# A change to a kernel

A Trainium2 kernel in raw Bass. Each change is traced through the code before it is run; then its result is given, and at the end why.

## The inputs

From the reference program:

~~~python
D_MODEL = 2048
BATCH = 1
SEQ = 256
DEPTH = 1
CHUNK = 64
Q_BLOCK = 2 * CHUNK
MIX_WIDTH = D_MODEL
ATTN_WIDTH = MIX_WIDTH // 2
ATTN_HEADS = 8
ATTN_HEAD_DIM = ATTN_WIDTH // ATTN_HEADS
LRU_WIDTH = MIX_WIDTH - ATTN_WIDTH
LRU_BLOCKS = 8
LRU_BLOCK_DIM = LRU_WIDTH // LRU_BLOCKS
CONV_WIDTH = 4
LRU_C = 8.0
OFF_Q = 0
OFF_K = OFF_Q + ATTN_WIDTH
OFF_V = OFF_K + ATTN_WIDTH
OFF_F = OFF_V + ATTN_WIDTH
OFF_LX = OFF_F + ATTN_HEADS
OFF_LY = OFF_LX + LRU_WIDTH
IN_COLS = OFF_LY + LRU_WIDTH
PEER_HEADS = 8
PEER_N_KEYS = 128
PEER_N_EXPERTS = PEER_N_KEYS * PEER_N_KEYS
PEER_QUERY_DIM = 256
PEER_HALF = PEER_QUERY_DIM // 2
PEER_TOPK = 16
PEER_TOKEN_BLOCK = 128
N_ADA = 6
EPS = 1e-6
DEPTH_2 = 2
N_A = DEPTH_2 // 2
N_B = DEPTH_2 - N_A
SSM_WIDTH = D_MODEL
SSM_GROUP = 16
SSM_GROUPS = SSM_WIDTH // SSM_GROUP
SSM_STATE = 64
N_HEADS = 16
N_KV = 4
HPG = N_HEADS // N_KV
HEAD_DIM = D_MODEL // N_HEADS
ATT_WIDTH = N_HEADS * HEAD_DIM
N_BRANCH = 3
CMP_LEN = 32
CMP_STRIDE = 16
def setup_inputs(seed=0):
    out = dict(first_inputs(seed))
    for name, value in second_inputs(seed + 1).items():
        if name != "x":
            out[name + "_2"] = value
    return out
def setup_inputs(seed=0):
    import zlib
    import numpy as np
    out = dict(_drawn_inputs(seed))
    spreads = {}
    factors = {'conv_b': 3.9,
     'lru_b_a': 8.0,
     'lru_b_x': 8.0,
     'g_attn_out': 2.811,
     'norm_g_2': 8.0,
     'mod_b_2': 8.0,
     'ssm_lam_re_2': 8.0,
     'ssm_b_re_2': 2.834,
     'ssm_b_im_2': 2.784,
     'ssm_c_re_2': 2.868,
     'ssm_c_im_2': 2.815,
     'ssm_b_glu_2': 8.0,
     'kv_norm_g_2': 8.0,
     'kv_mod_b_2': 8.0,
     'cmp_pe_2': 23.472,
     'cmp_b1_2': 39.889,
     'cmp_b2_2': 64.0,
     'final_norm_g_2': 8.179}
    for name, (base, spread) in spreads.items():
        noise = np.random.default_rng([zlib.crc32(name.encode()), seed]).standard_normal(out[name].shape)
        drawn = base * np.exp(spread * noise) if base else spread * noise
        out[name] = __import__('jax').numpy.asarray(drawn.astype(out[name].dtype))
    for name, factor in factors.items():
        out[name] = (out[name] * factor).astype(out[name].dtype)
    return out
~~~

## The kernel

This version passes the check below. Parts that the changes do not touch are left out, as marked.

~~~python
import concourse.bass as bass
from concourse import mybir
from contextlib import ExitStack
import numpy as np
F32 = mybir.dt.float32
F32R = mybir.dt.float32r
BF16 = mybir.dt.bfloat16
U32 = mybir.dt.uint32
I32 = mybir.dt.int32
ALU = mybir.AluOpType
ACT = mybir.ActivationFunctionType
AX = mybir.AxisListType.X
P = 128
T = 256
D = 2048
KT = D // P
# ... lines 17 to 61 left out
    before = list(BANK_USES)[:list(BANK_USES).index(stage)]
    return 1 + sum(BANK_USES[b][m % 4 // 2] for b in before) + m // 4 + 1
def use_of(stage, i, pos):
    return CHUNK0[stage] // R + (STAGES[stage][0] // R) * i + pos // R
VEC = [("b_ada", 96), ("b_mod2", 128), ("g_mix", 16), ("g_ffn", 16),
       ("g_final", 16), ("g_merge", 16), ("g_l0", 16), ("g_l1", 16), ("g_kv", 16), ("g_final2", 16),
       ("conv_w", 32), ("conv_b", 8), ("lru_b_a", 8), ("lru_b_x", 8), ("lru_lambda", 8), ("ssm_d", 16),
       ("b_glu", 16), ("cmp_b1", 2), ("cmp_b2", 2), ("cmp_pe", 64), ("lam_re", 64), ("lam_im", 64), ("c_col", 16)]
VOFF = {}
for _name, _n in VEC:
    VOFF[_name] = sum(n for m, n in VEC if m in VOFF)
NVEC = sum(n for _, n in VEC)
def build(nc, a):
    ctx = ExitStack()
    with ctx:
        def sb(name, shape, dt=F32):
            return ctx.enter_context(nc.sbuf_tensor(name, shape, dt))
        def sem(name):
# ... lines 80 to 90 stand in the diff
        hots = ExitStack()
        with hots:
            hotA = hots.enter_context(nc.sbuf_tensor("hotA", [P, 4, 8, P], F32))
            hotB = hots.enter_context(nc.sbuf_tensor("hotB", [P, 4, 8, P], F32))
        experts = ExitStack()
        with experts:
            Ghi = experts.enter_context(nc.sbuf_tensor("Ghi", [P, 8, T], F32R))
            Glo = experts.enter_context(nc.sbuf_tensor("Glo", [P, 8, T], F32R))
            vhi = experts.enter_context(nc.sbuf_tensor("vhi", [P, 2, 2, 512], F32R))
            vlo = experts.enter_context(nc.sbuf_tensor("vlo", [P, 2, 2, 512], F32R))
            y = experts.enter_context(nc.sbuf_tensor("y", [P, 2, D], F32))
        Hhi = sb("Hhi", [P, KT, T], F32R)
        Hlo = sb("Hlo", [P, KT, T], F32R)
        whi = sb("whi", [P, 2, 8, P], F32R)
        wlo = sb("wlo", [P, 2, 8, P], F32R)
        early_g = y[:, 0, 0:4 * T].rearrange("p (a b) -> p a b", a=4)
        vec = sb("vec", [P, NVEC])
        mod_ab = sb("mod_ab", [P, 2, 224])
        mod = mod_ab[:, 0]
        sums = sb("sums", [P, R, 2])
        head_sums = sb("head_sums", [P, 2, 3])
        gain = sb("gain", [P, 5, KT])
        cond = sb("cond", [P, D])
        cst = sb("cst", [P, 2])
        ident = sb("ident", [P, P])
        ones = sb("ones", [P, T])
        iota_t = sb("iota_t", [P, T])
        cmp_neg = sb("cmp_neg", [P, 2, NCMP])
        cmp_one = sb("cmp_one", [P, 2, NCMP])
        in16 = sb("in16", [P, 8])
        par16 = sb("par16", [P, 2])
        in64 = sb("in64", [P, 2])
        neg64 = sb("neg64", [P, 2])
        ident16 = sb("ident16", [P, P], BF16)
        causal16 = sb("causal16", [P, P], BF16)
        iota16b = sb("iota16b", [P, P], BF16)
# ... lines 127 to 141 stand in the diff
        WB = ctx.enter_context(nc.psum_tensor("work_b", [P, 512], F32))
        WC = ctx.enter_context(nc.psum_tensor("work_c", [P, 512], F32))
        WD = ctx.enter_context(nc.psum_tensor("work_d", [P, 512], F32))
        def V(name, n=None):
            o = VOFF[name]
            return vec[:, o:o + (n or dict(VEC)[name])]
        class Region:
            def __init__(self, at=0):
                self.at = at
            def __call__(self, *shape, parts=P, dt=None):
                n = int(np.prod(shape))
                v = arena[0:parts, self.at:self.at + n]
                self.at += n
                assert self.at <= NA, self.at
                if dt is not None:
                    v = v.bitcast(dt)
                if len(shape) == 1:
                    return v
                names = "abcdef"[:len(shape)]
                return v.rearrange(f"p ({' '.join(names)}) -> p {' '.join(names)}",
                                   **{k: s for k, s in zip(names[1:], shape[1:])})
        r = Region()
# ... lines 164 to 169 left out
        PT = r(3, P)
        xc, rg, ig, ut, at_, t1, t2, gx = [r(T) for _ in range(8)]
        gate_w = r(2, P)
        w_f = Region(18568)(KT, 8)
        rowmax, rowsum, rowrec = r(2), r(2), r(2)
        sp8, lam_t = r(2, 8), r(3, 8)
        fl = r(6, T, parts=8)
        cm = r(2, T, parts=8)
        SQ = Region(14472)(KT, T)
        itmp = Region(14472)(T, dt=I32)
        SQ2 = Region()(KT, T)
        rstd1 = hotA[:, 0, 0:2, :].rearrange("p a b -> p (a b)")
        b_f = sb("b_f", [8, 1])
        r = Region()
        cols = r(2, T)
        weight = var[:, 0]
        peer_sums = sd[:, 0, 0:16].rearrange("p (a b) -> p a b", a=2)
# ... lines 187 to 197 stand in the diff
        Qp = r(2, T)
        S4 = r(4, P)
        v1f, v2f = r(TOPK), r(TOPK)
        i1u, i2u = r(TOPK, dt=U32), r(TOPK, dt=U32)
        i1f, i2f = r(TOPK), r(TOPK)
        cand = r(TOPK, TOPK)
        vs = r(TOPK)
        ic, ich, icl = r(TOPK, dt=U32), r(TOPK, dt=U32), r(TOPK, dt=U32)
        chf, clf = r(TOPK), r(TOPK)
        hot1, hot2 = r(TOPK, TOPK), r(TOPK, TOPK)
        picked = r(3, 2, HEADS, TOPK)
        pmax, psum_, prec = r(2, HEADS), r(2, HEADS), r(2, HEADS)
        r = Region()
        Y = r(KT, T)
        SZ = r(KT, T)
        BB = r(2, KT, 64)
        theta = r(PAIRS + 4)
        mag = r(PAIRS)
        disc = arena[:, 2 * KT * T:r.at]
        CC = r(2, PAIRS, 16)
        ssm_at = r.at
# ... lines 219 to 228 left out
        r = Region()
# ... lines 230 to 233 left out
        disc_in = arena[:, 0:r.at]
        pe_ = [r(PAIRS) for _ in range(3)]
        e = [r(KT, 64) for _ in range(3)]
        assert r.at <= 2 * KT * T
        r = Region(ssm_at - 2 * PAIRS * 16)
        e += [r(KT, 64) for _ in range(4)]
        assert r.at <= 14472
        r = Region()
# ... lines 242 to 247 left out
        nsa_at = r.at
        W1 = [r(CMP_L, P), H[:].rearrange("p a b -> p (a b)").rearrange("p (a b) -> p a b", b=P)]
# ... lines 250 to 252 left out
        r = Region(nsa_at)
# ... lines 254 to 261 left out
        SZn = H[:, 0:6, :].rearrange("p (a b) c -> p a b c", a=2)
# ... lines 263 to 266 left out
        bank_free = [sem(f"bank{i}_free") for i in range(4)]
# ... lines 268 to 270 left out
        vec_loaded = [sem(f"vec{i}_loaded") for i in range(2)]
        vec_free = [sem(f"vec{i}_free") for i in range(2)]
        prep_loaded = [sem(f"prep{i}_loaded") for i in range(2)]
        early_stored = [sem(f"early{i}_stored") for i in range(4)]
        stage_end = sem("stage_end")
        params = sem("params_loaded")
        vec_in = sem("vec_in")
        x_loaded = sem("x_loaded")
        S = {}
        def s(name):
            if name not in S:
                S[name] = sem(name)
            return S[name]
        for name in ("consts_ready cond_ready prod_ready biased merged_scaled "
                     "disc_e disc_saved c_col_ready scale_in_psum scale_row scale_col lam_ready cond_loaded disc_loaded w1b_used "
                     "squares_ready scaled_squares sums_ready var_ready sd_ready scaled_ready f_in_psum f_ready "
                     "log1p_ready gatew_loaded qk_ready vt_ready cm_ready scores_ready negmax_ready "
# ... lines 288 to 294 stand in the diff
                     "sn_in_psum negmax2 exps2 probs2 ptn_in_psum ptn_ready on_in_psum sz_ready combined "
                     "out_ready stored").split():
            s(name)
        block = ctx.enter_context(nc.Block())
        def meet(eng, state):
            eng.drain().then_inc(stage_end, 1)
            state[0] += 4
            eng.wait_ge(stage_end, state[0])
        GRANTED = dict(pe=('gates_in_psum', 's_in_psum', 'on_in_psum'), act=('attn_ready', 'pt_ready', 'lru_u_ready'),
                       dve=('lru_done', 's_ready', 'g_ready', 'combined'))
        NORMS = dict(mix=0, merged=1, ffn=2, final=3, l0=4, l1=5, final2=6)
        def loaded(eng, stage, i, pos):
            eng.wait_ge(slot_loaded[pos % R], 16 * (use_of(stage, i, pos) + 1))
        LATE = dict(ssm_out=0, kv=16, nsa=40, w_o=104)
        def half_of(stage, c, half):
            return 2 * (LATE[stage] + c) + half
        def late_product(eng, stage, c):
            eng.wait_ge(s("half_done"), half_of(stage, c, 1) + 3)
# ... lines 313 to 318 left out
        def _(sp):
# ... lines 320 to 323 left out
            def plain(stage, src, at=0):
                body, n = STAGES[stage][0:2]
                with sp.Fori(0, n) as i:
                    for pos in range(body):
                        load(stage, i, pos, src[at + body * i + pos])
# ... lines 329 to 366 left out
            sp.wait_ge(s("g_ready"), 33)
# ... lines 368 to 391 left out
            for j in range(4):
                sp.wait_ge(s("out_ready"), 4 * j + 4)
                sp.dma_start(a["out"][:, 4 * j:4 * j + 4, :], SQ[:, 4 * j:4 * j + 4, :]).then_inc(s("stored"), 16)
            sp.wait_ge(s("stored"), 64)
        @block.tensor
        def _(pe):
            mm = nc.tensor.matmul
            met = [0]
            uses = [0, 0, 0, 0]
            def gemm(stage, i, pos, out, bank, need=None, rhs=H, halves=(0, 1)):
                if need is not None:
                    pe.wait_ge(bank_free[bank], need + 1)
                if 0 in halves:
                    loaded(pe, stage, i, pos)
                for half in halves:
                    for k in range(8 * half, 8 * half + 8):
                        last = mm(out, ring[:, pos % R, k, :], rhs[:, k, :], start=(k == 0), stop=(k == KT - 1))
# ... lines 409 to 432 stand in the diff
                for half in halves:
                    n = half_of(stage, c, half)
                    pe.wait_ge(s("whi_ready"), n + 1)
                    for k in range(8):
                        kk = 8 * half + k
                        if rows is not None:
                            pe.wait_ge(s("h_ready"), rows + kk + 1)
                        mm(out, whi[:, half, k, :], Hhi[:, kk, :], start=(kk == 0), stop=False)
                        mm(out, whi[:, half, k, :], Hlo[:, kk, :], start=False, stop=False)
                    pe.wait_ge(s("wlo_ready"), n + 1)
                    for k in range(8):
                        kk = 8 * half + k
                        last = mm(out, wlo[:, half, k, :], Hhi[:, kk, :], start=False, stop=(kk == KT - 1))
                        if half == 1 and k == 0:
                            last.then_inc(slot_free[pos % R], 1)
                    last.then_inc(s("half_done"), 1)
            def gemm_rows(stage, i, g, db, hf, before, part=0):
                pos = AT[stage, "peer_v", 8 * g + 2 * db + hf] if stage == "early" else 8 + 2 * db + hf
                pair = banks[2 * (db % 2):2 * (db % 2) + 2]
                if hf == 0:
                    for th in range(2):
                        b = 2 * (db % 2) + th
                        pe.wait_ge(bank_free[b], uses[b] + before + db // 2 + 1)
                for half in range(2):
                    q = (16 * g if stage == "early" else 80 + 32 * i) + 4 * db + 2 * hf + half
                    pe.wait_ge(s("vhi_ready"), q + 1)
                    for th in range(2):
                        tok = slice(P * th, P * th + P)
                        for k in range(2):
                            n = 4 * hf + 2 * half + k
                            if db == 0 and th == 0:
                                pe.wait_ge(s("g_ready"), 8 * g + n + 2)
                            mm(pair[th][:], G_hi[part][:, n, tok], vhi[:, half, k, :], start=(n == 0), stop=False)
                            mm(pair[th][:], G_lo[part][:, n, tok], vhi[:, half, k, :], start=False, stop=False)
                    pe.wait_ge(s("vlo_ready"), q + 1)
# ... lines 468 to 474 left out
                    last.then_inc(s("v_used"), 1)
# ... lines 476 to 498 left out
            def plain(stage, rhs=H):
# ... lines 500 to 523 left out
            for b in range(4):
                pe.wait_ge(s("scale_row"), b + 1)
                for j in range(4 * b, 4 * b + 4):
                    last = mm(WB[:, j:j + 1], scale_row[:, j, :], ones[0:1, 0:1], start=True, stop=True)
# ... lines 528 to 530 left out
            for k in range(KT):
                last = mm(WB[0:8, 0:T], w_f[:, k, :], H[:, k, :], start=(k == 0), stop=(k == KT - 1))
# ... lines 533 to 620 left out
            def spread_tokens(u):
                h = u % 4
                pe.wait_ge(s("hot_ready"), u + 1)
                for m in (2 * u, 2 * u + 1):
                    pe.wait_ge(s("spread_copied"), m + 1)
                    bank = (WA, WB, WC)[m % 3]
                    for j in range(4):
                        last = mm(bank[:, P * j:P * j + P], hotA[:, h, 4 * (m % 2) + j, :], hotB[:, h, 4 * (m % 2) + j, :],
                                  start=True, stop=True)
                    last.then_inc(s("hot_used"), 1)
# ... lines 631 to 642 left out
            pe.wait_ge(s("flo_ready"), 4)
# ... lines 644 to 651 left out
            pe.wait_ge(s("y_done"), 1)
            for k in range(KT):
                pe.wait_ge(bank_free[k % 4], uses[k % 4] + k // 4 + 1)
                for th in range(2):
                    last = nc.tensor.transpose(banks[k % 4][:, P * th:P * th + P], y[:, th, P * k:P * k + P], ident[:])
                last.then_inc(s("y_turned"), 1)
# ... lines 658 to 724 left out
            pe.sem_inc(s("half_done"), 2)
            for g in range(16):
                gemm_split("ssm_out", 0, 3 * (g // 2) + g % 2, g, banks[g % 4][:, 0:T], g % 4, uses[g % 4] + g // 4,
                           rows=0 if g == 0 else None)
# ... lines 729 to 732 left out
            for c in range(24):
                gemm_split("kv", c // 8, c % 8, c, banks[c % 4][:, 0:T], c % 4, uses[c % 4] + c // 4,
                           rows=KT if c == 0 else None)
# ... lines 736 to 767 left out
            for k in range(KT):
                pe.wait_ge(s("h_ready"), 2 * KT + k + 1)
# ... lines 770 to 827 left out
            for c in range(16):
                gemm_split("w_o", c // 8, c % 8, c, banks[c % 4][:, 0:T], c % 4, uses[c % 4] + c // 4,
                           rows=3 * KT if c == 0 else None)
# ... lines 831 to 835 left out
        def _(act):
            A = nc.scalar.activation
            met = [0]
            def vec_sum(i, pos, n, col, half):
                act.wait_ge(s("prod_ready"), 2 * (8 * i + n) + half + 1)
                w = ring[:, pos % R, 8 * half:8 * half + 8, :].rearrange("p k n -> p (k n)")
                A(w, w, ACT.Copy, accum_out=mod_ab[:, half, bass.ds(col, 1)])
                if half == 1:
                    act.drain().then_inc(slot_free[pos % R], 1)
            def high(stage, i, pos, c, halves=(0, 1)):
                if 0 in halves:
                    loaded(act, stage, i, pos)
                for half in halves:
                    act.wait_ge(s("half_done"), half_of(stage, c, half) + 1)
                    A(whi[:, half], ring[:, pos % R, 8 * half:8 * half + 8, :], ACT.Copy).then_inc(s("whi_ready"), 1)
            def norm_high(call, bias):
                for k in range(KT):
                    act.wait_ge(s("scaled_ready"), KT * call + k + 1)
                    A(Hhi[:, k, :], SQ[:, k, :], ACT.Identity, bias=bias[:, k:k + 1]).then_inc(s("hhi_ready"), 1)
# ... lines 855 to 857 left out
            def new_squares(stage, p):
                for m in range(*PIECES[p]):
                    act.wait_ge(bank_free[m % 4], tile_done(stage, m))
# ... lines 861 to 866 left out
            def norm_bias(call, bias):
                for k in range(KT):
                    act.wait_ge(s("scaled_ready"), KT * call + k + 1)
                    A(H[:, k, :], SQ[:, k, :], ACT.Identity, bias=bias[:, k:k + 1]).then_inc(s("biased"), 1)
            for name in GRANTED["act"]:
                act.sem_inc(s(name), 1)
            for b in range(4):
                act.sem_inc(bank_free[b], 1)
# ... lines 875 to 888 left out
            for b in range(4):
                act.wait_ge(s("scale_in_psum"), b + 1)
                A(scale_row[:, 4 * b:4 * b + 4, :], banks[b][0:1, :].rearrange("p (a b) -> p a b", a=4), ACT.Copy)\
                    .then_inc(s("scale_row"), 1)
# ... lines 893 to 906 left out
            with act.Fori(0, HEADS) as i:
                product(act, "heads", i, 3)
                A(Qh, banks[0][:, 0:T], ACT.Copy, scale=SCALE)
                A(Kh, banks[0][:, T:2 * T], ACT.Copy).then_inc(bank_free[0], 1)
# ... lines 911 to 924 left out
                A(VTh, banks[1][:, 0:T], ACT.Copy)
                act.drain().then_inc(s("vt_ready"), 1)
                act.wait_ge(s("vrows_in_psum"), i + 1)
                A(Vr.rearrange("p a b -> p (a b)"), banks[1][:, T:2 * T], ACT.Copy).then_inc(s("vrows_ready"), 1)
                act.drain().then_inc(bank_free[1], 1)
                act.wait_ge(s("pt_in_psum"), i + 1)
                A(PT.rearrange("p a b -> p (a b)"), WB[:, 0:3 * P], ACT.Copy).then_inc(s("pt_ready"), 1)
# ... lines 932 to 935 left out
                A(LY, banks[3][:, 0:T], ACT.Gelu_apprx_tanh).then_inc(bank_free[3], 1)
                act.drain().then_inc(s("ly_ready"), 1)
                act.wait_ge(s("attn_in_psum"), i + 1)
                A(M[:, bass.ds(i, 1), :], WA[:, 0:T], ACT.Copy).then_inc(s("attn_ready"), 1)
# ... lines 940 to 947 left out
            act.dma_start(disc_in, a["disc_in"]).then_inc(s("ssm_loaded"), 16)
            act.wait_ge(s("ssm_loaded"), 16)
            A(pst, pst, ACT.Exp)
            A(bst_, bst_, ACT.Exp)
            act.drain().then_inc(s("disc_a"), 1)
            act.wait_ge(s("disc_b"), 1)
# ... lines 954 to 959 left out
            act.drain().then_inc(s("disc_c"), 1)
            act.wait_ge(s("disc_done"), 1)
# ... lines 962 to 969 left out
            def early_hidden(stage, i, pos, n, buf, use, bank):
                product(act, stage, i, pos)
                act.wait_ge(early_stored[buf], 16 * (use + 1))
                A(early_g[:, buf, :], banks[bank][:, 0:T], ACT.Gelu_apprx_tanh).then_inc(bank_free[bank], 1)
                act.drain().then_inc(s("early_gelu"), 1)
                act.wait_ge(s("early_gelu"), n + 1)
                act.dma_start(a["early_n"][n], early_g[:, buf, :]).then_inc(early_stored[buf], 16)
            with act.Fori(0, 2) as i:
                for h in range(4):
                    n = 4 * i + h
                    act.wait_ge(s("s_in_psum"), n + 1)
                    for half in range(2):
                        product(act, "topk", i, 5 * h + half)
                        A(Qp[:, half, :], banks[half][:, 0:T], ACT.Copy).then_inc(bank_free[half], 1)
# ... lines 984 to 993 left out
            for w in range(3):
                A((cols[:, 0, :], cols[:, 1, :], weight)[w], (WA, WB, WC)[w][:, 0:T], ACT.Copy)
            meet(act, met)
            act.dma_start(cond[:], a["c2"].broadcast_to([P, D])).then_inc(s("cond_loaded"), 16)
            act.sem_inc(s("spread_copied"), 3)
# ... lines 999 to 1002 left out
            def copy_tokens(m):
                act.wait_ge(s("hot_used"), m + 1)
# ... lines 1005 to 1007 left out
                A(spread[:, block % 2, :, 4 * (m % 16):4 * (m % 16) + 4],
                  (WA, WB, WC)[m % 3][:].rearrange("p (t j) -> p j t", j=P), ACT.Copy).then_inc(s("spread_copied"), 1)
                if m % 16 == 15:
                    act.drain().then_inc(s("block_copied"), 1)
                    act.wait_ge(s("block_copied"), block + 1)
# ... lines 1013 to 1017 left out
            def early_high(g, n):
                act.wait_ge(s("weighed"), 8 * g + n + 1)
                A(G_hi[g % 2][:, n, :], hid[:, g % 2, n, :], ACT.Copy).then_inc(s("ghi_ready"), 1)
            def v_high(stage, i, q, half, pos):
                if half == 0:
                    loaded(act, stage, i, pos)
                act.wait_ge(s("v_used"), q + half + 1)
                A(vhi[:, half], v_half(pos, half), ACT.Copy).then_inc(s("vhi_ready"), 1)
# ... lines 1026 to 1041 left out
            for b in range(4):
                act.wait_ge(early_stored[b], 16 * 9)
            for g in range(4):
                for j in range(8):
                    for half in range(2):
                        if g + j > 0:
                            v_high("early", 0, 16 * g + 2 * j, half, AT["early", "peer_v", 8 * g + j])
                    if g < 3:
                        early_high(g + 1, j)
                    if j == 1 and g < 2:
                        act.wait_ge(s("g_ready"), 8 * g + 9)
                        load_prep(g + 2)
                    if g == 2 and j % 2 == 1:
                        m = j // 2
                        A(Fhi[:, 4 * m:4 * m + 4, :], H[:, 4 * m:4 * m + 4, :], ACT.Copy).then_inc(s("fhi_ready"), 1)
            with act.Fori(0, 12) as i:
                act.dma_start(Wg[:, 0].rearrange("p a b c -> p a (b c)"), a["dense"][i + 4]).then_inc(prep_loaded[0], 16)
# ... lines 1059 to 1065 stand in the diff
                    A(Ghi[:, n, :], GL[:, n % 2, :], ACT.Copy).then_inc(s("ghi_ready"), 1)
                def half_high(c, half):
                    v_high("peer", i, 64 + 32 * i + 2 * c, half, c)
                for half in range(2):
                    half_high(0, half)
                for n in range(8):
                    for half in range(2):
                        half_high(n + 1, half)
                    gelu(n)
                    if n > 0:
                        gelu_high(n - 1)
                gelu_high(7)
                for c in range(9, 16):
                    for half in range(2):
                        half_high(c, half)
            for p, (lo, hi) in enumerate(PIECES):
                new_squares("turn", p)
                if p == 0:
                    act.dma_start(disc, a["disc"]).then_inc(s("disc_loaded"), 16)
                    act.dma_start(CC, a["ssm_c"]).then_inc(s("disc_loaded"), 16)
                for k in range(lo, hi):
                    A(SQ2[:, k, :], x[:, k, :], ACT.Square, scale=V("g_final")[:, k:k + 1]).then_inc(s("scaled_squares"), 1)
            norm_sqrt("final")
            norm_sqrt("l0")
            norm_bias(2, mod[:, 96:112])
            act.wait_ge(s("disc_loaded"), 32)
            meet(act, met)
            def table(duo, par, n, free):
                act.wait_ge(s("frac_ready"), n + 1)
                if free is not None:
# ... lines 1096 to 1101 left out
            def u_out(i, t):
                product(act, "ssm", i, 2 * t)
                act.wait_ge(s("y_read"), 2 * i + t + 1)
                A(Us[:, t % 2, :], banks[2 * t % 4][:, 0:T], ACT.Copy).then_inc(bank_free[2 * t % 4], 1)
                act.drain().then_inc(s("u_ready"), 1)
            def ssm_tile(i, t, first=False, last=False):
# ... lines 1108 to 1114 left out
                A(SZ[:, bass.ds(tile, 1), :], banks[b][:, 0:T], ACT.Silu).then_inc(bank_free[b], 1)
# ... lines 1116 to 1124 left out
            for j in range(4):
                A(Y[:, 4 * j:4 * j + 4, :], Y[:, 4 * j:4 * j + 4, :], ACT.Gelu_apprx_tanh).then_inc(s("y_gelu"), 1)
            for g in range(16):
                product(act, "glu", 0, GLU_W[g])
                act.wait_ge(s("glu_free"), g + 1)
                A(glt[:, g % 2, :], banks[g % 4][:, 0:T], ACT.Sigmoid,
                  bias=V("b_glu")[:, g:g + 1]).then_inc(bank_free[g % 4], 1)
                act.drain().then_inc(s("sig_ready"), 1)
                if g > 0:
                    act.wait_ge(s("sz_made"), g)
                    A(Hhi[:, g - 1, :], SZ[:, g - 1, :], ACT.Copy).then_inc(s("hhi_ready"), 1)
                if g == 14:
                    high("ssm_out", 0, 0, 0)
            act.wait_ge(s("sz_made"), 16)
            A(Hhi[:, 15, :], SZ[:, 15, :], ACT.Copy).then_inc(s("hhi_ready"), 1)
# ... lines 1140 to 1151 left out
            for c in range(25):
                if 0 < c < 24:
                    high("kv", c // 8, c % 8, c)
                if c > 0:
                    late_product(act, "kv", c - 1)
                    A(KVT[:, c - 1, :], banks[(c - 1) % 4][:, 0:T], ACT.Copy).then_inc(bank_free[(c - 1) % 4], 1)
                    act.drain().then_inc(s("kv_ready"), 1)
            for g in range(KV):
                act.wait_ge(s("vr_in_psum"), g + 1)
                A(VR[:, g].rearrange("p a b c -> p (a b c)"), (WA, WB)[g % 2][:], ACT.Copy).then_inc(s("vr_ready"), 1)
            norm_high(4, mod[:, 144:160])
            for b in range(2):
                act.wait_ge(s("b1e_ready"), 1)
                A(GC, WC[:, 64 * b:64 * b + KV * NCMP], ACT.Gelu_apprx_tanh, bias=b1e[:, b:b + 1])\
# ... lines 1166 to 1171 left out
            A(VCr[0:NCMP].rearrange("p a b -> p (a b)"), WA[0:NCMP, :], ACT.Copy)
# ... lines 1173 to 1175 left out
            def nsa_group(g, last=False):
                def q_out(hh):
                    late_product(act, "nsa", 16 * g + hh)
                    A(Qg[:, hh, :], banks[hh][:, 0:T], ACT.Copy, scale=SCALE).then_inc(bank_free[hh], 1)
                    act.drain().then_inc(s("q_ready2"), 1)
                def z_silu(hh, br):
                    c = 4 + 3 * hh + br
                    late_product(act, "nsa", 16 * g + c)
                    A(SZn[:, hh % 2, br, :], banks[c % 4][:, 0:T], ACT.Silu).then_inc(bank_free[c % 4], 1)
# ... lines 1185 to 1195 left out
                for hh in range(HPG):
# ... lines 1197 to 1215 left out
                    for br in range(2):
                        A(PTn[:, br].rearrange("p a b -> p (a b)"), (WA, WB)[br][:, 0:3 * P], ACT.Copy)
                    A(PTc[0:NCMP].rearrange("p a b -> p (a b)"), WC[0:NCMP, 0:T], ACT.Copy)
# ... lines 1219 to 1234 left out
            for j in range(8):
                A(Hhi[:, 2 * j:2 * j + 2, :], O[:, 2 * j:2 * j + 2, :], ACT.Copy).then_inc(s("hhi_ready"), 2)
# ... lines 1237 to 1247 left out
        def _(dve):
            v = nc.vector
            met = [0]
            def vec_sum(stage, i, pos, col, half):
# ... lines 1252 to 1254 left out
                v.tensor_tensor_reduce(w, w, cond[:, D // 2 * half:D // 2 * half + D // 2], 1.0, 0.0, ALU.mult, ALU.add,
# ... lines 1256 to 1262 left out
            def low(stage, pos, c, halves=(0, 1)):
                for half in halves:
                    dve.wait_ge(s("whi_ready"), half_of(stage, c, half) + 1)
                    v.tensor_tensor(wlo[:, half], ring[:, pos % R, 8 * half:8 * half + 8, :], whi[:, half].bitcast(F32),
                                    ALU.subtract).then_inc(s("wlo_ready"), 1)
            def norm_low(src, g, bias, rows):
                for k in range(KT + 2):
# ... lines 1270 to 1272 left out
                    if k >= 2:
                        dve.wait_ge(s("hhi_ready"), rows + k - 1)
                        v.scalar_tensor_tensor(Hlo[:, k - 2, :], SQ[:, k - 2, :], bias[:, k - 2:k - 1],
                                               Hhi[:, k - 2, :].bitcast(F32), ALU.add, ALU.subtract)\
                            .then_inc(s("h_ready"), 1)
            def norm_rstd(name, width):
# ... lines 1279 to 1281 left out
                for g in range(groups):
                    v.tensor_scalar(var[:, g], (WA, WB)[g][:, 0:T], 1.0 / width, EPS, ALU.mult, ALU.add)
# ... lines 1284 to 1294 left out
            def modulated_gain(n, g, scale):
                v.tensor_scalar(gain[:, n, :], scale, 1.0, None, ALU.add)
# ... lines 1297 to 1299 left out
            def take_mod(lo, hi):
                dve.drain()
                v.tensor_tensor(mod[:, lo:hi], mod[:, lo:hi], mod_ab[:, 1, lo:hi], ALU.add)
                dve.drain()
                v.tensor_tensor(mod[:, lo:hi], mod[:, lo:hi],
                                vec[:, VOFF["b_ada"] + lo:VOFF["b_ada"] + hi], ALU.add)
                dve.drain()
            def residual(stage, i, g, pos, gate):
                product(dve, stage, i, pos)
                m = 8 * i + g
                v.scalar_tensor_tensor(x[:, bass.ds(m, 1), :], banks[g % 4][:, 0:T], gate[:, bass.ds(m, 1)],
                                       x[:, bass.ds(m, 1), :], ALU.mult, ALU.add).then_inc(bank_free[g % 4], 1)
# ... lines 1312 to 1327 left out
            v.tensor_tensor(mod[:, 16:32], WB[:, 0:KT], vec[:, VOFF["b_ada"] + 16:VOFF["b_ada"] + 32], ALU.add)
# ... lines 1329 to 1336 left out
            v.tensor_tensor(sp8[:, 0, :], sp8[:, 0, :], lam_t[:, 2, :], ALU.add)
# ... lines 1338 to 1342 left out
            v.tensor_scalar(fl[:, 0, :], WB[0:8, 0:T], b_f[:, 0:1], None, ALU.add).then_inc(s("f_ready"), 1)
# ... lines 1344 to 1349 left out
            v.tensor_tensor_scan(fl[:, 5, :], ones[0:8, :], fl[:, 4, :], 0.0, ALU.mult, ALU.add)
# ... lines 1351 to 1354 left out
            with dve.Fori(0, HEADS) as i:
# ... lines 1356 to 1359 left out
                v.tensor_copy(LX[:, 3:3 + T], banks[2][:, 0:T]).then_inc(bank_free[2], 1)
                dve.drain()
                v.tensor_scalar(xc, LX[:, 0:T], conv_w[:, bass.ds(i, 1), 0], V("conv_b")[:, bass.ds(i, 1)],
                                ALU.mult, ALU.add)
                for w in range(1, 4):
                    dve.drain()
                    v.scalar_tensor_tensor(xc, LX[:, w:w + T], conv_w[:, bass.ds(i, 1), w], xc, ALU.mult, ALU.add)
                dve.drain().then_inc(s("xc_ready"), 1)
                whole_vec("heads", i, 2, 32 + 3 * i)
                for n in range(3):
                    dve.wait_ge(head_loaded[n], 16 * (i + 1))
                    for half in range(2):
                        w = head_vec[:, n, D // 2 * half:D // 2 * half + D // 2]
                        ins = v.tensor_tensor_reduce(w, w, cond[:, D // 2 * half:D // 2 * half + D // 2], 1.0, 0.0,
                                                     ALU.mult, ALU.add, accum_out=head_sums[:, half, n:n + 1])
# ... lines 1375 to 1384 left out
                v.tensor_scalar(t1, ut, 1.0, None, ALU.add)
# ... lines 1386 to 1399 left out
                v.tensor_tensor_scan(t1, at_, gx, 0.0, ALU.mult, ALU.add)
# ... lines 1401 to 1407 left out
            norm_scale(H, M, V("g_merge"), groups=2)
            dve.drain().then_inc(s("merged_scaled"), 1)
            lr, li = bl[:, 0], bl[:, 1]
            for g in range(16):
# ... lines 1412 to 1415 left out
                if g == 8:
                    dve.wait_ge(s("disc_c"), 1)
# ... lines 1418 to 1428 left out
                if g == 10:
                    tt(e[0], e[0], e[1], ALU.add)
# ... lines 1431 to 1441 left out
                if g == 12:
                    tt(BB[:, 0], BB[:, 0], e[1], ALU.subtract)
                    tt(BB[:, 1], BB[:, 1], e[2], ALU.add)
                    dve.drain().then_inc(s("disc_done"), 1)
# ... lines 1446 to 1461 left out
            with dve.Fori(0, HEADS) as i:
# ... lines 1463 to 1465 left out
                for tt in range(2):
# ... lines 1467 to 1471 left out
                    v.tensor_tensor(cand, v1f.unsqueeze(2).broadcast_to([P, TOPK, TOPK]),
                                    v2f.unsqueeze(1).broadcast_to([P, TOPK, TOPK]), ALU.add)
# ... lines 1474 to 1488 left out
                    for w, hot in enumerate((hot1, hot2)):
                        v.tensor_reduce(picked[:, w, tt, bass.ds(i, 1), :].rearrange("p a b -> p (a b)"), hot, AX, ALU.add)
# ... lines 1491 to 1499 left out
            v.tensor_reduce(psum_, picked[:, 2], AX, ALU.add)
# ... lines 1501 to 1510 left out
            for u in range(32):
                h = u % 4
                if u >= 4:
                    dve.wait_ge(s("hot_used"), 2 * u - 6)
# ... lines 1515 to 1521 left out
            def v_low(q, half, pos):
                dve.wait_ge(s("vhi_ready"), q + half + 1)
                v.tensor_tensor(vlo[:, half], v_half(pos, half), vhi[:, half].bitcast(F32), ALU.subtract)\
                    .then_inc(s("vlo_ready"), 1)
            def add_rows(q, db):
                dve.wait_ge(s("v_used"), q + 4 * db + 6)
                for th in range(2):
                    part = y[:, th, 512 * db:512 * db + 512]
                    v.tensor_tensor(part, banks[2 * (db % 2) + th][:], part, ALU.add)\
                        .then_inc(bank_free[2 * (db % 2) + th], 1)
            def early_weigh(g, n):
                h = hid[:, g % 2, n, :].rearrange("p (a b) -> p a b", a=4)
                v.tensor_tensor(h, h, Wg[:, g % 2, :, n, :], ALU.mult).then_inc(s("weighed"), 1)
            def early_low(g, n):
                dve.wait_ge(s("ghi_ready"), 8 * g + n + 1)
                v.tensor_tensor(G_lo[g % 2][:, n, :], hid[:, g % 2, n, :], G_hi[g % 2][:, n, :].bitcast(F32), ALU.subtract)\
                    .then_inc(s("g_ready"), 1)
# ... lines 1539 to 1543 left out
            dve.wait_ge(s("y_clear"), 1)
            for g in range(4):
                for j in range(8):
# ... lines 1547 to 1558 left out
                    if g == 2 and j % 2 == 1:
                        m = j // 2
                        dve.wait_ge(s("fhi_ready"), m + 1)
                        v.tensor_tensor(Flo[:, 4 * m:4 * m + 4, :], H[:, 4 * m:4 * m + 4, :],
                                        Fhi[:, 4 * m:4 * m + 4, :].bitcast(F32), ALU.subtract).then_inc(s("flo_ready"), 1)
                if g < 3:
                    early_low(g + 1, 7)
                    add_rows(16 * g, 3)
            for b in range(2):
                dve.sem_inc(vec_free[b], 1)
            with dve.Fori(0, 12) as i:
                def weigh(n):
                    b = GL[:, n % 2, :].rearrange("p (a b) -> p a b", a=4)
                    if n == 0:
                        dve.wait_ge(prep_loaded[0], 64 + 16 * (i + 1))
                    dve.wait_ge(s("gelu_ready"), 8 * i + n + 1)
                    v.tensor_tensor(b, b, Wg[:, 0, :, n, :], ALU.mult).then_inc(s("weighed"), 1)
                def gelu_low(n):
                    dve.wait_ge(s("ghi_ready"), 32 + 8 * i + n + 1)
# ... lines 1578 to 1583 stand in the diff
                    if half == 0:
                        dve.wait_ge(vec_loaded[n % 2], 64 * i + 16 * (n // 2 + 1))
                    w = vbuf[:, n % 2, D // 2 * half:D // 2 * half + D // 2]
                    ins = v.tensor_tensor_reduce(w, w, cond[:, D // 2 * half:D // 2 * half + D // 2], 1.0, 0.0,
                                                 ALU.mult, ALU.add, accum_out=peer_sums[:, half, n:n + 1])
                    if half == 1:
                        ins.then_inc(vec_free[n % 2], 1)
                for half in range(2):
                    half_low(0, half)
                add_rows(32 * i + 48, 3)
# ... lines 1594 to 1603 stand in the diff
                    vector((c - 1) // 2, (c - 1) % 2)
                    half_low(c, 1)
                    if c % 2 == 0:
                        add_rows(64 + 32 * i + 16, c // 2 - 5)
                vector(7, 1)
                dve.drain()
                v.tensor_copy(mod_ab[:, :, bass.ds(100 + 8 * i, 8)], peer_sums)
            add_rows(64 + 32 * 11 + 16, 3)
            dve.drain().then_inc(s("y_done"), 1)
            for k in range(KT):
                dve.wait_ge(s("y_turned"), k + 1)
                v.scalar_tensor_tensor(x[:, k, :], banks[k % 4][:, 0:T], mod[:, 80 + k:81 + k], x[:, k, :],
                                       ALU.mult, ALU.add).then_inc(bank_free[k % 4], 1)
            take_mod(96, 196)
            modulated_gain(2, V("g_l0"), mod[:, 112:128])
            v.tensor_tensor(gain[:, 2, :], gain[:, 2, :], V("g_final"), ALU.mult)
            dve.wait_ge(s("sums_ready"), NORMS["final"] + 1)
            v.tensor_scalar(var[:, 0], WA[:, 0:T], 1.0 / D, EPS, ALU.mult, ALU.add)
# ... lines 1622 to 1627 left out
            v.tensor_scalar(var[:, 1], var[:, 1], 1.0 / D, EPS, ALU.mult, ALU.add)
# ... lines 1629 to 1637 left out
            def fraction(tile, duo):
                for k in range(2):
                    angle = theta[:, bass.ds(4 * tile + 2 * duo + k, 1)]
                    v.tensor_scalar(ph[duo][:, k, :], iota_t[:], angle, None, ALU.mult)
                    v.tensor_scalar(P1[:, k, :], iota_t[:], angle, MAGIC, ALU.mult, ALU.add)
# ... lines 1643 to 1645 left out
            def y_out(i, t):
                tile = 2 * i + t
                dve.wait_ge(s("y_pair"), 4 * tile + 9)
                v.scalar_tensor_tensor(Y[:, bass.ds(tile, 1), :], Us[:, t % 2, :], V("ssm_d")[:, bass.ds(tile, 1)],
                                       WC[:, 0:T], ALU.mult, ALU.add)
                dve.drain().then_inc(s("y_read"), 1)
            def ssm_tile(i, t, first=False, last=False):
                tile = 2 * i + t
                for j in range(4):
# ... lines 1655 to 1661 left out
                    v.tensor_tensor(bu[:, 0, :], P1[:, 0, :], P2[:, 1, :], ALU.add)
# ... lines 1663 to 1666 left out
                    for ri in range(2):
                        scan = v.tensor_tensor_scan(Z[:, j % 2, ri, :], m, bu[:, ri, :], 0.0, ALU.mult, ALU.add)
# ... lines 1669 to 1685 left out
            def gated_low(k):
                dve.wait_ge(s("hhi_ready"), k + 1)
                v.tensor_tensor(Hlo[:, k, :], SZ[:, k, :], Hhi[:, k, :].bitcast(F32), ALU.subtract)\
                    .then_inc(s("h_ready"), 1)
            for g in range(16):
# ... lines 1691 to 1693 left out
                v.tensor_tensor(SZ[:, g, :], P2[:, g % 2, :], SZ[:, g, :], ALU.mult).then_inc(s("sz_made"), 1)
# ... lines 1695 to 1701 left out
            def late_residual(stage, g, gate):
                late_product(dve, stage, g)
                v.scalar_tensor_tensor(x[:, g, :], banks[g % 4][:, 0:T], gate[:, g:g + 1], x[:, g, :],
                                       ALU.mult, ALU.add).then_inc(bank_free[g % 4], 1)
# ... lines 1706 to 1723 left out
            v.tensor_tensor(b1e, WC[:, 128:130], V("cmp_b1"), ALU.add).then_inc(s("b1e_ready"), 1)
            meet(dve, met)
            gates = GT.rearrange("p t (b n) -> p t b n", b=3)
            def nsa_group(g, last=False):
# ... lines 1728 to 1733 left out
                for hh in range(HPG):
# ... lines 1735 to 1772 left out
                    v.tensor_tensor(ot[:, 0, :], ot[:, 0, :], ot[:, 1, :], ALU.add)
                    dve.drain()
                    v.tensor_tensor(O[:, bass.ds(n, 1), :], ot[:, 0, :], ot[:, 2, :], ALU.add)
# ... lines 1776 to 1786 left out
            for j in range(8):
                dve.wait_ge(s("hhi_ready"), 3 * KT + 2 * j + 2)
                v.tensor_tensor(Hlo[:, 2 * j:2 * j + 2, :], O[:, 2 * j:2 * j + 2, :],
                                Hhi[:, 2 * j:2 * j + 2, :].bitcast(F32), ALU.subtract).then_inc(s("h_ready"), 2)
# ... lines 1791 to 1801 left out
        def _(pool):
# ... lines 1803 to 1827 left out
            gp.tensor_tensor(par16[:], i16[:, :, 0], i16[:, :, 1], ALU.add)
            gp.tensor_scalar(neg64[:], in64[:], -1.0, None, ALU.mult)
            for k in (2, 3):
                pool.drain()
                gp.tensor_tensor(par16[:], par16[:], i16[:, :, k], ALU.add)
# ... lines 1833 to 1837 left out
            pool.wait_ge(s("disc_a"), 1)
# ... lines 1839 to 1847 left out
            tt(e[4], e[4], e[5], ALU.add)
            pool.drain().then_inc(s("disc_e"), 1)
            for ang, tmp in ((e[1], e[2]), (pe_[1], pe_[2])):
                gp.tensor_scalar(ang, ang, 1.0 / (2 * np.pi), None, ALU.mult)
                pool.drain()
                gp.tensor_scalar(tmp, ang, MAGIC, None, ALU.add)
# ... lines 1854 to 1860 left out
            pool.drain().then_inc(s("disc_b"), 1)
# ... lines 1862 to 1874 left out
            pool.sem_inc(s("v_used"), 2)
# ... lines 1876 to 1879 left out
            pool.drain().then_inc(s("y_clear"), 1)
# ... lines 1881 to 1896 left out
            def ssm_tile(i, t, last=False):
                tile = 2 * i + t
                for j in range(4):
# ... lines 1900 to 1906 left out
                    gp.tensor_tensor(X[:, j % 2, 1, :], Q2[:, 0, :], Q1[:, 1, :], ALU.add)
# ... lines 1908 to 2001 left out
~~~

## The check

Each version is built for the chip and then run in the instruction-level simulator with its race detector on. The run must end, and the outputs must be finite and agree with the reference within bounds. A version can fail by a data race, a semaphore race, a deadlock, NaN or inf, wrong values, a read of memory that it has not written, or a refusal by the build. The simulator fills memory that was never written with NaN and refuses most reads of bytes that still belong to an earlier tile.

## Change 1, to the kernel above

~~~diff
--- before.py
+++ after.py
@@ -80,11 +80,6 @@
             return ctx.enter_context(nc.semaphore(name))
         ring = sb("ring", [P, R, KT, P])
         x = sb("x", [P, KT, T])
-        rows = ExitStack()
-        with rows:
-            H = rows.enter_context(nc.sbuf_tensor("H", [P, KT, T], F32))
-        Flo = sb("Flo", [P, KT, T], F32R)
-        scale_row = H[0:1, 0:8, :].rearrange("p a (b c) -> p (a b) c", b=2)
         beside = ExitStack()
         with beside:
             head_vec = beside.enter_context(nc.sbuf_tensor("head_vec", [P, 3, D], F32))
@@ -127,15 +122,23 @@
         var = sb("var", [P, 2, T])
         sd = sb("sd", [P, 2, T])
         rstd = sb("rstd", [P, 2, T])
+        wide = ExitStack()
+        with wide:
+            FF = wide.enter_context(nc.sbuf_tensor("FF", [P, 2, KT, T], F32R))
+        rows = ExitStack()
+        with rows:
+            H = rows.enter_context(nc.sbuf_tensor("H", [P, KT, T], F32))
+        Flo = sb("Flo", [P, KT, T], F32R)
+        scale_row = H[0:1, 0:8, :].rearrange("p a (b c) -> p (a b) c", b=2)
         NA = 18800
         BELOW = 2 * T + 2 * (8 * T + 4 * 512)
         shared = ExitStack()
         with shared:
             arena = shared.enter_context(nc.sbuf_tensor("arena", [P, NA], F32))
+        Fhi = sb("Fhi", [P, KT, T], F32R)
         below = sb("below", [P, BELOW])
         Ghi2 = sb("Ghi2", [P, 8, T], F32R)
         Glo2 = sb("Glo2", [P, 8, T], F32R)
-        Fhi = sb("Fhi", [P, KT, T], F32R)
         above = sb("above", [P, NA - BELOW - 32 * T])
         banks = [ctx.enter_context(nc.psum_tensor(f"bank{i}", [P, 512], F32)) for i in range(4)]
         WA = ctx.enter_context(nc.psum_tensor("work_a", [P, 512], F32))
@@ -187,11 +190,11 @@
         GL = rstd
         spread_at = r.at
         spread = r(2, P, 64)
-        r = Region(spread_at)
+        r = Region(16 * T + spread_at)
         hid = r(2, 8, T)
         Wg = r(2, 4, 8, 64)
         vbuf = hid.rearrange("p a b c -> p a (b c)")
-        assert r.at == BELOW
+        assert r.at == 16 * T + BELOW
         G_hi, G_lo = [Ghi, Ghi2], [Glo, Glo2]
         r = Region(5 * T)
         k12 = r(2, HEADS, P)
@@ -288,7 +291,7 @@
                      "exps_ready probs_ready xc_ready gates_in_psum lru_u_ready lru_t_ready lru_sq_ready "
                      "ly_ready lru_done vrows_in_psum vrows_ready pt_in_psum pt_ready attn_in_psum attn_ready "
                      "k_loaded peerq_ready s_in_psum s_ready vs_ready vs_exp picked_ready cols_in_psum hot_ready "
-                     "fhi_ready flo_ready hot_used spread_copied block_copied early_gelu gelu_ready weighed ghi_ready g_ready vhi_ready vlo_ready v_used y_done y_turned y_clear sz_made hhi_ready h_ready whi_ready wlo_ready half_done ssm_loaded disc_a disc_b disc_c disc_done "
+                     "fhi_ready flo_ready hot_used spread_copied hidden_summed block_copied early_gelu gelu_ready low_copied weighed ghi_ready g_ready vhi_ready vlo_ready v_used y_done y_turned y_clear sz_made hhi_ready h_ready whi_ready wlo_ready half_done ssm_loaded disc_a disc_b disc_c disc_done "
                      "masks_built u_ready bu_in_psum bu_read frac_ready table_ready z_ready q_ready "
                      "y_pair gelu_free glu_free y_read y_gelu sig_ready w1_loaded kv_ready vr_in_psum vr_ready "
                      "b1e_ready cmp_gelu cmp2_in_psum kc_ready vc_in_psum gt_in_psum vg_ready q_ready2 "
@@ -409,24 +412,25 @@
                 if 1 in halves:
                     last.then_inc(slot_free[pos % R], 1)
             def gemm_experts(i, n, before):
-                out = banks[n % 4][:, 0:T]
+                bank = banks[n % 4]
                 pe.wait_ge(bank_free[n % 4], uses[n % 4] + before + n // 4 + 1)
                 for half in range(2):
                     q = 64 + 32 * i + 2 * n + half
                     u_hi, u_lo = [w[:, half].rearrange("p k n -> p (k n)").rearrange("p (k n) -> p k n", k=8)
                                   for w in (vhi, vlo)]
+                    def by_high(k):
+                        kk = 8 * half + k
+                        return mm(bank[:].rearrange("p (a b) -> p a b", a=2), u_hi[:, k, :], FF[:, :, kk, :],
+                                  start=(kk == 0), stop=(kk == KT - 1))
                     pe.wait_ge(s("vhi_ready"), q + 1)
-                    for k in range(8):
-                        kk = 8 * half + k
-                        mm(out, u_hi[:, k, :], Fhi[:, kk, :], start=(kk == 0), stop=False)
-                        mm(out, u_hi[:, k, :], Flo[:, kk, :], start=False, stop=False)
+                    for k in range(7):
+                        by_high(k)
                     pe.wait_ge(s("vlo_ready"), q + 1)
                     for k in range(8):
-                        kk = 8 * half + k
-                        last = mm(out, u_lo[:, k, :], Fhi[:, kk, :], start=False, stop=(kk == KT - 1))
+                        last = mm(bank[:, T:2 * T], u_lo[:, k, :], Fhi[:, 8 * half + k, :], start=False, stop=False)
                         if half == 1 and k == 0:
                             last.then_inc(slot_free[n % R], 1)
-                    last.then_inc(s("v_used"), 1)
+                    by_high(7).then_inc(s("v_used"), 1)
             def gemm_split(stage, i, pos, c, out, bank, need=None, halves=(0, 1), rows=None):
                 if need is not None:
                     pe.wait_ge(bank_free[bank], need + 1)
@@ -1059,7 +1063,9 @@
                 def gelu(n):
                     act.wait_ge(s("v_used"), 64 + 32 * i + 2 * n + 2 + 2)
                     act.wait_ge(s("gelu_free"), 8 * i + n + 1)
-                    A(GL[:, n % 2, :], banks[n % 4][:, 0:T], ACT.Gelu_apprx_tanh).then_inc(bank_free[n % 4], 1)
+                    A(GL[:, n % 2, :], banks[n % 4][:, 0:T], ACT.Copy).then_inc(s("low_copied"), 1)
+                    act.wait_ge(s("hidden_summed"), 8 * i + n + 1)
+                    A(GL[:, n % 2, :], GL[:, n % 2, :], ACT.Gelu_apprx_tanh)
                     act.drain().then_inc(s("gelu_ready"), 1)
                 def gelu_high(n):
                     act.wait_ge(s("weighed"), 32 + 8 * i + n + 1)
@@ -1578,6 +1584,11 @@
                     v.tensor_tensor(Glo[:, n, :], GL[:, n % 2, :], Ghi[:, n, :].bitcast(F32), ALU.subtract)\
                         .then_inc(s("g_ready"), 1)
                     dve.drain().then_inc(s("gelu_free"), 1)
+                def hidden_sum(n):
+                    dve.wait_ge(s("low_copied"), 8 * i + n + 1)
+                    v.tensor_tensor(GL[:, n % 2, :], banks[n % 4][:, T:2 * T], GL[:, n % 2, :], ALU.add)\
+                        .then_inc(bank_free[n % 4], 1)
+                    dve.drain().then_inc(s("hidden_summed"), 1)
                 def half_low(c, half):
                     v_low(64 + 32 * i + 2 * c, half, c)
                 def vector(n, half):
@@ -1594,10 +1605,11 @@
                 for n in range(8):
                     half_low(n + 1, 0)
                     vector(n // 2, n % 2)
-                    half_low(n + 1, 1)
-                    weigh(n)
                     if n > 0:
                         gelu_low(n - 1)
+                    half_low(n + 1, 1)
+                    hidden_sum(n)
+                    weigh(n)
                 gelu_low(7)
                 for c in range(9, 16):
                     half_low(c, 0)
~~~

### Trace

1. The diff, hunk by hunk.
- H, Flo and `scale_row` leave their place before `beside`.
- They return after `rstd`, behind a temporary FF `[P, 2, KT, T]`. Fhi moves to the head of the arena overlay.
- hid, Wg and vbuf shift by 16*T words.
- Two semaphores are added, `hidden_summed` and `low_copied`.
- `gemm_experts` reads FF as a 512-column moving operand, fills a whole bank, and places the low products before the last high one.
- ACT `gelu` becomes a Copy, a wait, and an in-place Gelu.
- DVE gains `hidden_sum`.
- The DVE n loop puts `gelu_low(n - 1)` before `half_low(n + 1, 1)`, then `hidden_sum(n)`, then `weigh(n)`.

2. Does FF cover Flo and Fhi exactly? FF takes 2*16*256 = 8192 words and is released. H takes 4096 words at that base and is released, and Flo takes the same 4096. The arena starts right behind, is released, and Fhi takes its first 4096 words. So FF[:, 0] is Flo and FF[:, 1] is Fhi. Their writers are the ACT Copy into Fhi (`fhi_ready`) and the DVE subtraction into Flo (`flo_ready`). PE has `pe.wait_ge(s("flo_ready"), 4)`, and DVE waited for `fhi_ready` before each of those four increments. Both halves are written before the first read.

3. Arena sums. BELOW = 512 + 2*(2048 + 2048) = 8704. Fhi is 0..4096, below 4096..12800, Ghi2 12800..14848, Glo2 14848..16896, and above is 18800 - 8704 - 8192 = 1904 words, ending at 18800. The old assertion gives spread_at = 512. The new region starts at 4608, hid ends at 8704, Wg at 12800, and 12800 == 4096 + 8704 holds. Total space does not grow.

4. Wg now lies in spread slot 1 (8704..16896), where it lay in slot 0 before. Can it be loaded while block 3 is still being stored from slot 1? Peer waits use `64 + 16 * (i + 1)` on `prep_loaded[0]`, so two `load_prep` calls give 64, which is two DMAs each, fitting one for hid and one for Wg. Wg holds all four 64-token blocks, so its source needs block 3 stored already. The body of `load_prep` is left out, but that data dependence covers the move. Fhi over cols and spread slot 0 is written only at g == 2, after those preps. SQ2 and disc overwrite this area only in the turn stage, behind `y_done`.

5. PE arithmetic. The operand FF[:, :, kk, :] is [128, 2, 256], 512 columns into one 2 KiB bank, which is the limit and is legal. kk = 0 has start and clears and overwrites the whole bank. The low products use start=False on columns 256..511, whose bits are then set, so they accumulate. By half: high 0..6, low 0..7, high 7; then high 8..14, low 8..15, high 15 with stop. Columns 0..255 hold hi*Flo and columns 256..511 hold hi*Fhi + lo*Fhi. Their sum is the old value. `v_used` sits on the last matmul, and the Trainium skill's TensorE page says matmuls complete in program order, so vhi and vlo are both finished with.

6. Bank access by ACT and DVE. ACT copies columns 0..T and increments `low_copied` on the Copy itself. DVE waits `8 * i + n + 1` before reading columns T..2T, so there is no collision. `tensor_tensor` has one PSUM input and one SBUF input, which is legal. `bank_free` is now raised by DVE after its read, which follows ACT's read. In this loop `add_rows` is also DVE, so the increments come from one queue.

7. Now the two queues in the n loop, i = 0. ACT's printed order is unchanged: `half_high(n + 1, half)` twice, `gelu(n)`, then `if n > 0: gelu_high(n - 1)`. DVE's new order is `half_low(n + 1, 0)`, vector, `gelu_low(n - 1)`, `half_low(n + 1, 1)`, `hidden_sum(n)`, `weigh(n)`.
Trip n = 0: ACT makes vhi for chunk 1, copies GL slot 0, sets `low_copied` = 1 and waits `hidden_summed` >= 1. DVE does both low halves of chunk 1 with no `gelu_low`, then `hidden_sum(0)` gives 1. ACT runs Gelu and sets `gelu_ready` = 1; `weigh(0)` gives `weighed` = 33. This trip completes.

8. Trip n = 1. ACT does vhi for chunk 2. The second half needs `v_used` from PE on chunk 1; chunk 1's low halves were made in trip 0, so it can proceed. ACT enters `gelu(1)`: Copy, `low_copied` = 2, then `act.wait_ge(s("hidden_summed"), 8 * i + n + 1)`, that is >= 2. DVE does `half_low(2, 0)` and vector(0, 1), then `gelu_low(0)`, whose first line is `dve.wait_ge(s("ghi_ready"), 32 + 8 * i + n + 1)`, that is >= 33.

9. Who can raise `ghi_ready` to 33? The early stage gives one per `early_high(g, n)`, four groups of eight, 32 in all, and `early_low` waits for `8 * g + n + 1` with no grant offset. The 33rd comes from `gelu_high(0)`, which ACT issues after `gelu(1)`. ACT is inside `gelu(1)` waiting for `hidden_summed` >= 2, which only `hidden_sum(1)` raises, and DVE issues that after `gelu_low(0)`. The loop closes: ACT waits on DVE's `hidden_sum(1)`, and DVE waits on ACT's `gelu_high(0)`. Each queue runs its waits in its own order, so neither passes.

10. Was the cycle absent before? The old DVE ran `weigh(1)` before `gelu_low(0)`, and the old `gelu(1)` waited only for PE and `gelu_free`. ACT could therefore reach `gelu_high(0)`, whose only need is `weighed` >= 33. The new wait inside `gelu` together with moving `gelu_low` ahead makes the cycle. GL having two slots does not help, since the block lies in queue order.

11. Could something earlier fail? The layout, matmul flags and new operands closed above. The parts of `load_prep` and the early stage left out show nothing against them, and the stall lies on every schedule in the first peer iteration. The forecast is a hang at n = 1, i = 0, with ACT on `hidden_summed`, DVE on `ghi_ready`, and PE soon starved of the low half of chunk 2.

Verdict before the run: it deadlocks (chance of passing: 3 in 100).

### Result

The version read memory that it had not written, or went out of bounds.

~~~text
RuntimeError: Attempt to read data for sbuf tensor FF (id: 42) accessed memory that's potentially conflicting with
  - Flo (line 78, 
~~~

## Trying a fix

The message is cut after Flo's "(line 78,"; id 42 belongs to FF. `FF` reaches `gemm_experts` as `FF[:, :, kk, :]`, but its lower 4096 words were last written by DVE through the separate tensor `Flo`, and its upper 4096 by ACT through `Fhi`. Step 2 proves equal addresses, not equal ownership, and the added FF operand sets the refusal off. Tensors such as `y` are used after release under their own name, so a repair can make the writers and every reader of both halves go through FF while the later allocations still reserve the space. `Fhi` has the same slip as `Flo`. The stall of steps 8 to 10 is a second fault, not yet reached: with DVE's new order kept, `gelu_high(n - 1)` must precede the wait in `gelu(n)`. Moving it on ACT keeps DVE's new order.

~~~diff
--- before.py
+++ after.py
@@ -129,5 +129,6 @@
         with rows:
             H = rows.enter_context(nc.sbuf_tensor("H", [P, KT, T], F32))
-        Flo = sb("Flo", [P, KT, T], F32R)
+        sb("Flo", [P, KT, T], F32R)
+        Flo = FF[:, 0]
         scale_row = H[0:1, 0:8, :].rearrange("p a (b c) -> p (a b) c", b=2)
         NA = 18800
@@ -136,5 +137,6 @@
         with shared:
             arena = shared.enter_context(nc.sbuf_tensor("arena", [P, NA], F32))
-        Fhi = sb("Fhi", [P, KT, T], F32R)
+        sb("Fhi", [P, KT, T], F32R)
+        Fhi = FF[:, 1]
         below = sb("below", [P, BELOW])
         Ghi2 = sb("Ghi2", [P, 8, T], F32R)
@@ -1078,7 +1080,7 @@
                     for half in range(2):
                         half_high(n + 1, half)
-                    gelu(n)
                     if n > 0:
                         gelu_high(n - 1)
+                    gelu(n)
                 gelu_high(7)
                 for c in range(9, 16):
~~~

Both halves are now written and read through FF, at unchanged addresses and with unchanged space. ACT raises `ghi_ready` to 33 before `gelu(1)` waits; it needs only `weighed` 33 from the preceding trip. `half_high(2, 1)` already waits for `v_used` 70, the same count as `gelu(1)`, so Ghi is no less protected. Risks are a left-out use needing a tensor handle, and a left-out load or store around the moved Wg. The printed order supports a pass. Chance of passing: 80 in 100.

The patched version passed the check.

The run confirms that both halves may be read once `Flo` and `Fhi` are views of FF; it was not run on a chip. Those two hunks move no byte, so they mend the allocation's bookkeeping. The third removes the stall, though no run tested it alone. It gives up issuing ACT's Copy in `gelu(n)` ahead of the wait for `weigh(n - 1)`. Moving DVE's `gelu_low(n - 1)` behind `hidden_sum(n)` would also break the cycle.

## Why change 1 failed

The checker goes by the tensor's name as well as the address: bytes last written under one allocation may, for most reads, not be read through another that lies over them. The rule is inferred from the message and the passing run, in which the later allocations still reserve the bytes but the writes and reads go through FF. Before the change each product read Fhi or Flo under the name it was written by. At the same addresses a chip would read the intended bytes, so this fault is the checker's only.

The second fault follows from in-order queues: two queues hang when each waits for an increment that the other issues only after its own wait. Before the change `gelu(n)` waited for nothing that stood behind `gelu_low(n - 1)`. A chip would hang on this one too.

The trace in hindsight. Step 2 went wrong. It worked out that FF[:, 0] lies on Flo and FF[:, 1] on Fhi, then closed with "Both halves are written before the first read", as if equal addresses and a wait on `flo_ready` sufficed. The printed `with wide:` releases FF, the two `sb` calls own its bytes later, and no printed line of the failing version writes under the name FF. Step 11's "closed above" repeats the error.

The first FF read is in chunk 0, before the stall that steps 7 to 10 place at n = 1, so the forecast of a hang missed what the run reported. The stall itself recounts correctly. No run shows it; the patched version, which passed, lacks it because ACT issues `gelu_high(n - 1)` before `gelu(n)`.

To carry over. When a new tensor is laid over others to read them as one operand, check under which name the bytes were last written, since matching addresses and semaphores do not satisfy this checker.
